# A change to a kernel

A Trainium2 kernel in raw Bass. Each change is traced through the code before it is run; then its result is given, and at the end why.

## The inputs

From the reference program:

~~~python
D_MODEL = 1024
BATCH = 1
SEQ = 256
DEPTH = 2
CHUNK = 64
Q_BLOCK = 128
EPS = 1e-6
N_A_LAYERS = DEPTH // 2
N_B_LAYERS = DEPTH - N_A_LAYERS
A_HEADS = 6
A_HEAD_DIM = 128
A_WIDTH = A_HEADS * A_HEAD_DIM
CONV_K = 4
B_HEADS = 6
QK_NOPE = 128
QK_ROPE = 64
V_HEAD = 128
Q_LORA = 256
KV_LORA = 256
B_WIDTH = B_HEADS * V_HEAD
ROPE_THETA = 10000.0
N_MEM = 256
MEM_HEADS = 4
MEM_HEAD_DIM = 64
MEM_WIDTH = MEM_HEADS * MEM_HEAD_DIM
D_FF = 2816
MIX_WIDTH = A_WIDTH + MEM_WIDTH
A_IN = 4 * A_WIDTH + 2 * A_HEADS + MEM_WIDTH
B_IN = Q_LORA + MEM_WIDTH
DEPTH_2 = 1
SSM_EXPAND = 2
SSM_D_INNER = SSM_EXPAND * D_MODEL
SSM_HEAD_DIM = 64
SSM_HEADS = SSM_D_INNER // SSM_HEAD_DIM
SSM_GROUPS = 8
SSM_HEADS_PER_GROUP = SSM_HEADS // SSM_GROUPS
SSM_STATE = 128
SSM_CONV = 4
SSM_CHUNK = 128
SSM_CONV_DIM = SSM_D_INNER + 2 * SSM_GROUPS * SSM_STATE
ATT_HEADS = 8
ATT_HEAD_DIM = 128
ATT_WIDTH = ATT_HEADS * ATT_HEAD_DIM
MOBA_BLOCK = 256
MOBA_TOPK = 3
N_BRANCHES = 2
LN_EPS = 1e-5
def setup_inputs(seed=0):
    out = dict(first_inputs(seed))
    for name, value in second_inputs(seed + 1).items():
        if name != "x":
            out[name + "_2"] = value
    for name, value in third_inputs(seed + 2).items():
        if name != "x":
            out[name + "_3"] = value
    return out
def setup_inputs(seed=0):
    import zlib
    import numpy as np
    out = dict(_drawn_inputs(seed))
    spreads = {}
    factors = {'mem_norm': 7.171,
     'b_q_norm': 6.995,
     'kv_in_norm': 4.39,
     'kv_lat_norm': 4.418,
     'ffn_norm_3': 6.903,
     'mix_norm_3': 22.776,
     'b_scale_3': 3.243}
    for name, (base, spread) in spreads.items():
        noise = np.random.default_rng([zlib.crc32(name.encode()), seed]).standard_normal(out[name].shape)
        drawn = base * np.exp(spread * noise) if base else spread * noise
        out[name] = __import__('jax').numpy.asarray(drawn.astype(out[name].dtype))
    for name, factor in factors.items():
        out[name] = (out[name] * factor).astype(out[name].dtype)
    return out
~~~

## The kernel

This version passes the check below. Parts that the changes do not touch are left out, as marked.

~~~python
from contextlib import ExitStack, contextmanager
import numpy as np
import concourse.bass as bass
from concourse import mybir
F32 = mybir.dt.float32
F32R = mybir.dt.float32r
I32 = mybir.dt.int32
ALU = mybir.AluOpType
ACT = mybir.ActivationFunctionType
AX_X = mybir.AxisListType.X
P = 128
D = 1024
T = 256
NT = T // P
DC = D // P
# ... lines 16 to 20 left out
LEAD = 3
# ... lines 22 to 30 left out
GRP = 8
HPG = 4
SH = GRP * HPG
SP_ = 64
AH = 8
# ... lines 36 to 77 left out
    def up(self, by=1):
        self.sent += by
        return self.sem, by
# ... lines 81 to 84 left out
        self.block = None
        self.wl = self.sb("weights_lo", [P, SLOTS, SLOT], F32R)
        self.raw = nc.alloc_sbuf_tensor_at("weights_raw", [P, SLOTS, SLOT], F32, offset=nc.sbuf_base - SLOTS * SLOT * 4)
        self.wh = self.sb("weights_hi", [P, SLOTS, SLOT], F32R)
# ... lines 89 to 91 left out
        self.hi = self.sb("input_hi", [P, DC, T], F32R)
        self.lo = self.sb("input_lo", [P, DC, T], F32R)
        self.acc = ctx.enter_context(nc.psum_tensor("acc", [P, 4, 512], F32))
        self.work = ctx.enter_context(nc.psum_tensor("work", [P, 4, 512], F32))
        self.root, self.rstd = self.sb("root", [P, 2 * NT]), self.sb("inverse_root", [P, T + NT])
        self.half = self.sb("half_inverse_root", [P, NT])
# ... lines 98 to 100 left out
        self.rounded = ctx.enter_context(nc.semaphore("weights_rounded"))
        self.split = ctx.enter_context(nc.semaphore("weights_split"))
        self.used = ctx.enter_context(nc.semaphore("weights_used"))
# ... lines 104 to 106 left out
        self.turned, self.fed_hi, self.fed = (self.lasting("input_" + s) for s in ("turned", "rounded", "split"))
        self.squared, self.rooted, self.inverse, self.spread, self.summed, self.ready = (
            self.lasting("input_" + s) for s in ("squared", "rooted", "inverse", "diagonal", "row_summed", "row_ready"))
        self.halved = self.lasting("input_inverse_halved")
        self.normed, self.rows_loaded, self.centred, self.scaled = (
            self.lasting(s) for s in ("residual_normed", "gain_rows_loaded", "residual_centred", "residual_scaled"))
        self.items, self.landing = [], []
        self.issued = self.n_rounded = self.n_split = 0
        self.taken = 0
# ... lines 116 to 122 left out
    def c(self, name):
        a, b = CONSTS[name]
        return self.const[:, a:b]
# ... lines 126 to 134 left out
    def stage(self, items=0, join=False):
        first = self.taken
        self.taken += items
        if not join:
            self.close()
        if self.block is None:
            self.block = ExitStack()
            self.open = self.block.enter_context(self.nc.Block())
        yield self.open, first
        for s in self.semaphores.values():
            s.base, s.sent = s.base + s.sent, 0
# ... lines 146 to 155 left out
        _, kc, cols, _ = self.items[n]
        return self.raw[:, n % SLOTS, 0:kc * cols]
    def item(self, n):
        _, kc, cols, _ = self.items[n]
# ... lines 160 to 171 left out
    def round_weights(self, act, upto):
        upto = min(upto, self.taken + LEAD)
        while self.n_rounded < min(len(self.items), upto):
            n = self.n_rounded
            _, kc, cols, gain = self.items[n]
            raw, hi = self.raw_item(n), self.item(n)[0]
            act.wait_ge(self.landed[n % SLOTS].sem, self.landing[n])
            if gain is None:
                last = self.nc.scalar.activation(self.wh[:, n % SLOTS, 0:kc * cols], raw, ACT.Copy)
            else:
                g = self.g[gain[0]]
                for k in range(kc):
                    last = self.nc.scalar.activation(hi[:, k, :], raw[:, k * cols:(k + 1) * cols], ACT.Copy,
                                                     scale=g[:, gain[1] + k:gain[1] + k + 1])
            last.then_inc(self.rounded, 1)
            self.n_rounded += 1
    def split_weights(self, dve, upto):
        upto = min(upto, self.taken + LEAD)
        while self.n_split < min(len(self.items), upto):
            n = self.n_split
            _, kc, cols, gain = self.items[n]
            raw, hi, lo = self.raw_item(n), self.item(n)[0], self.item(n)[1]
            dve.wait_ge(self.rounded, n + 1)
            if gain is None:
                last = self.nc.vector.tensor_tensor(self.wl[:, n % SLOTS, 0:kc * cols], raw,
                                                    self.wh[:, n % SLOTS, 0:kc * cols].bitcast(F32), ALU.subtract)
            else:
                g = self.g[gain[0]]
                for k in range(kc):
                    last = self.nc.vector.scalar_tensor_tensor(
                        out=lo[:, k, :], in0=raw[:, k * cols:(k + 1) * cols], scalar=g[:, gain[1] + k:gain[1] + k + 1],
                        in1=hi[:, k, :].bitcast(F32), op0=ALU.mult, op1=ALU.subtract)
            last.then_inc(self.split, 1)
            self.n_split += 1
    def arrived(self, pe, n):
        pe.wait_ge(self.split, n + 1)
    def project(self, pe, n, out, pair, before=None):
        wh, wl = self.item(n)
        hi, lo = pair
        kc, cols = wh.shape[1], wh.shape[2]
        self.arrived(pe, n)
        parts = (cols + P - 1) // P
        if before is None:
            order = [(m, k) for m in range(parts) for k in range(kc)]
        else:
            order = [(m, k) for k0 in range(0, kc, 4) for m in range(parts) for k in range(k0, min(k0 + 4, kc))]
        for m, k in order:
            c = min(P, cols - m * P)
            o, ms = out[0:c, m * T:(m + 1) * T], slice(m * P, m * P + c)
            if m == 0 and before is not None:
                before(k)
            clear = k == 0 and (m % 2 == 0 or before is None)
            self.nc.tensor.matmul(o, wh[:, k, ms], hi[:, k, :], start=clear, stop=False, skip_group_check=True)
            self.nc.tensor.matmul(o, wh[:, k, ms], lo[:, k, :], start=False, stop=False, skip_group_check=True)
            last = self.nc.tensor.matmul(o, wl[:, k, ms], hi[:, k, :], start=False, stop=(k == kc - 1), skip_group_check=True)
        last.then_inc(self.used, 1)
    def accumulate(self, pe, n, pair, first, last_item):
        wh, wl = self.item(n)
        hi, lo = pair
# ... lines 231 to 245 left out
        wh, wl = self.item(n)
        hi, lo = pair
# ... lines 248 to 258 left out
        wh, wl = self.item(n)
        hi, lo = pair
# ... lines 261 to 272 left out
        wh, wl = self.item(n)
        hi, lo = pair
        t, half = q
        kc, ts, cols = wh.shape[1], slice(t * P, (t + 1) * P), slice(half * 512, (half + 1) * 512)
# ... lines 277 to 306 left out
        t, half = q
# ... lines 308 to 319 left out
class Feed:
    def __init__(self, K, src, order, gain=None, norm=False, row=False):
        self.K, self.src, self.order, self.gain, self.norm, self.row = K, src, order, gain, norm, row
        self.turns_left = 4
    def begin(self, ready, late=False):
        K = self.K
        self.late = late
        self.ready = ready
        self.n, K.feeds = K.feeds, K.feeds + 1
# ... lines 329 to 335 left out
    def turn(self, pe, i):
        K = self.K
        t, half = self.order[i]
        pe.wait_ge(*self.ready(i))
        if i >= 2:
            pe.wait_ge(*K.fed(4 * self.n + i - 1))
        for c in range(4):
            at = half * 512 + c * P
            last = K.nc.tensor.transpose(self.bank(i)[:, c * P:(c + 1) * P], self.src[:, t, at:at + P], K.c("ident"))
        last.then_inc(*K.turned.up())
        self.turns_left -= 1
    def round_quarter(self, act, i):
        K, nc = self.K, self.K.nc
        t, half = self.order[i]
        act.wait_ge(*K.turned(4 * self.n + i + 1))
        ts = slice(t * P, (t + 1) * P)
# ... lines 352 to 361 left out
        K, nc = self.K, self.K.nc
        t, half = self.order[i]
        dve.wait_ge(*K.fed_hi(4 * self.n + i + 1))
        ts = slice(t * P, (t + 1) * P)
# ... lines 366 to 376 left out
        K, nc = self.K, self.K.nc
# ... lines 378 to 388 left out
        K, nc = self.K, self.K.nc
# ... lines 390 to 395 left out
            nc.vector.tensor_tensor(K.diag[:, :, :], K.c("ident").unsqueeze(1).to_broadcast([P, NT, P]),
                                    self.rcol.unsqueeze(2).to_broadcast([P, NT, P]), ALU.mult).then_inc(*K.spread.up())
# ... lines 398 to 403 left out
        K = self.K
# ... lines 405 to 408 left out
        K = self.K
# ... lines 410 to 415 left out
    def await_part(self, pe, t, half):
        pe.wait_ge(*self.K.fed(4 * self.n + self.order.index((t, half)) + 1))
    def before_chunk(self, pe, k):
        if k == 0:
            while self.turns_left > (0 if self.late else 1):
                self.turn(pe, 4 - self.turns_left)
        if k == 2 and self.turns_left:
            self.turn(pe, 3)
        if k in (0, 4):
            for t in range(NT):
                self.await_part(pe, t, k // 4)
# ... lines 427 to 433 left out
        self.K, self.feed, self.order = K, feed, feed.order
    def begin(self):
        K = self.K
# ... lines 437 to 444 left out
        K, feed = self.K, self.feed
# ... lines 446 to 453 left out
        K, feed = self.K, self.feed
# ... lines 455 to 465 left out
class NormTail:
    early = False
    order = BY_TOKENS
    def __init__(self, K, feed, gain, bias=None):
        self.K, self.feed, self.rows = K, feed, [v for v in (gain, bias) if v is not None]
# ... lines 471 to 474 left out
        K = self.K
# ... lines 476 to 481 left out
        K = self.K
# ... lines 483 to 487 left out
    def scalar_part(self, act):
        K, nc, feed = self.K, self.K.nc, self.feed
# ... lines 490 to 498 left out
        K.round_weights(act, K.taken + 3)
        if feed:
            feed.square_rows(act)
# ... lines 502 to 507 stand in the diff
                K.add_quarter(dve, 2 * t + half, (t, half), self.quarter_at, last_item, alpha, scale_of)
                dve.wait_ge(*K.added(self.at + 2 * t + half + 1))
                nc.vector.bn_stats(K.stats[:, t, 6 * half:6 * half + 6], xt[:, halves[half]]).then_inc(*self.step.up())
# ... lines 511 to 528 left out
            for half in range(2):
                if self.shifted:
                    dve.wait_ge(*K.centred(self.centred_at + 2 * t + half + 1))
                nc.vector.scalar_tensor_tensor(out=xt[:, halves[half]], in0=xt[:, halves[half]], scalar=rstd,
                                               in1=self.rowbuf[:, 1 if self.shifted else 0, halves[half]], op0=ALU.mult,
                                               op1=ALU.add if self.shifted else ALU.mult).then_inc(*K.normed.up())
# ... lines 535 to 541 stand in the diff
class Input:
    def __init__(self, K, src, chunks=DC, pair=None):
        self.K, self.src, self.chunks = K, src, chunks
        self.hi, self.lo = pair or (K.hi, K.lo)
        self.before = 0
        self.rounded, self.split = K.count_of("source_rounded"), K.count_of("source_split")
# ... lines 548 to 561 left out
    def before_chunk(self, pe, k):
        pe.wait_ge(*self.split(k + 1))
# ... lines 564 to 579 left out
def plan_columns(K, w, c0, n, gain=None):
    for c in range(c0, c0 + n, FSTEP):
        K.columns(w, c, min(FSTEP, c0 + n - c), w.shape[0] // P, gain)
def load_inputs(K):
    nc, A = K.nc, K.A
    rows = K.ctx2.enter_context(K.fresh("vector_rows", [P, 4, P], F32))
    cleared, turned, copied = (K.count_of(s) for s in ("rows_cleared", "transposed", "copied"))
    first_constants, vectors_loaded = K.count_of("identity_loaded"), K.count_of("vectors_loaded")
    K.arrays_loaded = [K.lasting(f"{name}_loaded") for name in ("mem", "x")]
# ... lines 589 to 597 left out
    K.g, pieces, at = {}, [], 0
    for names, v in groups:
# ... lines 600 to 602 left out
        done = 0
# ... lines 604 to 635 left out
                last = nc.tensor.transpose(K.acc[:, 0, tile * P:(tile + 1) * P], rows[:, tile, :], K.c("ident"))
# ... lines 637 to 674 left out
def rms_norm(K, src, dst, gain, chunks=DC, squares=None):
    nc = K.nc
    squared, summed, rooted, inverse, normed = (K.count_of("norm_" + s) for s in
# ... lines 678 to 705 left out
def ffn(K, feed, tail, alpha=1.0, join=True):
    nc, norm = K.nc, feed.norm
    gated, gscaled, silued, hidden, hrounded, hsplit = (K.count_of(s) for s in (
        "gate_ready", "gate_scaled", "gate_silued", "hidden_ready", "hidden_rounded", "hidden_split"))
# ... lines 710 to 821 left out
def project_out(K, src, chunks, tail, alpha=1.0, inp=None):
    nc, passed = K.nc, inp
    inp = inp or Input(K, src, chunks=chunks)
    items = chunks // 2
    with ExitStack() as e, K.stage(items, join=passed is not None) as (block, n0):
# ... lines 827 to 870 left out
def project_features(K, src, chunks, dst, pair=None):
# ... lines 872 to 910 left out
    with K.stage(join=True) as (block, _):
# ... lines 912 to 917 left out
def project_jobs(K, jobs, inp=None, norm=False, scale=None, chunks_of=None, gated=None):
    nc = K.nc
    passed, scaled, multiplied = (K.count_of("projection_" + s) for s in ("passed_on", "scaled", "multiplied"))
    with ExitStack() as e:
        tmp = e.enter_context(K.fresh("projection", [P, 2, 2, T], F32)) if norm else None
        with K.stage(len(jobs), join=isinstance(inp, Feed)) as (block, n0):
# ... lines 924 to 991 left out
def project_tokens(K, dst_of, sizes, norm=False, func=ACT.Copy):
    nc = K.nc
    passed = K.count_of("projection_passed_on")
# ... lines 995 to 1026 left out
def project_conv(K, dst, taps, inp, norm=False, bias=None):
    nc = K.nc
    zeroed, raw, tap, silued = (K.count_of("conv_" + s) for s in ("zeroed", "raw_ready", "tap_added", "silued"))
# ... lines 1030 to 1033 left out
        with K.stage(items, join=isinstance(inp, Feed)) as (block, n0):
# ... lines 1035 to 1101 left out
def attend(K, heads, terms, v_of, out_of, scale, mask=None, width=P):
    nc = K.nc
    scored, scaled, maxed, negated, exped, inverse, normed, turned, turned_copied, mixed, copied = (
        K.count_of("attention_" + s) for s in ("scored", "scaled", "maxed", "negated", "exped", "inverse",
                                             "normed", "turned", "turned_copied", "mixed", "copied"))
# ... lines 1107 to 1708 left out
def latent_keys(K, x_in):
    nc = K.nc
    with ExitStack() as e:
# ... lines 1712 to 1721 left out
        passed = K.count_of("projection_passed_on")
        with K.stage(NH // 2) as (block, n0):
# ... lines 1724 to 1727 left out
            def _(pe):
                inp.before_chunk(pe, 1)
                for i in range(NH // 2):
                    wh, wl = K.item(n0 + i)
# ... lines 1732 to 1741 left out
                    for t in range(NT):
                        for j in range(2):
                            for k in range(2):
                                o, ts = K.work[:, vb, t * T + j * P:t * T + (j + 1) * P], slice(t * P, (t + 1) * P)
# ... lines 1746 to 1768 left out
def latent_mixer(K, x_in):
    nc = K.nc
    with ExitStack() as e:
# ... lines 1772 to 1777 left out
        inp, projected = Input(K, cq, chunks=2), K.count_of("head_projected")
        W = P + ROPE
        passed = K.count_of("projection_passed_on")
        with K.stage(2) as (block, n0):
# ... lines 1782 to 1785 left out
            def _(pe):
                inp.before_chunk(pe, 1)
                for hh in range(NH):
                    wh, wl = K.item(n0 + hh // 3)
# ... lines 1790 to 1829 left out
def hybrid_attention(K, feed, dtT):
    nc, bg = K.nc, K.g["b_gate"]
    with ExitStack() as e:
        sb = lambda name, shape, dt=F32: e.enter_context(K.fresh(name, shape, dt))
        q, k, v = sb("q_att", [P, AH, T]), sb("k_att", [P, AH, T]), sb("v_att", [P, NT, D])
        gate = sb("att_gates", [P, DC, T])
# ... lines 1836 to 1863 stand in the diff
                        last = nc.tensor.matmul(K.work[:, 2 + h % 2, t * T:(t + 1) * T], q[:, h, t * P:(t + 1) * P], k[:, h, :],
                                                start=True, stop=True)
                    last.then_inc(*scored.up())
                def turn(h):
                    pe.wait_ge(*normed(2 * h + 2))
                    if h >= 2:
                        pe.wait_ge(*taken(h - 1))
                    for t in range(NT):
                        for kt in range(NT):
                            last = nc.tensor.transpose(K.acc[:, 2 + h % 2, kt * T + t * P:kt * T + (t + 1) * P],
                                                       p_[:, h % 2, t, kt * P:(kt + 1) * P], K.c("ident"))
                    last.then_inc(*turned.up())
                def mix(h):
                    pe.wait_ge(*taken(h + 1))
                    if h >= 2:
                        pe.wait_ge(*split(h - 1))
                    for kt in range(NT):
# ... lines 1881 to 1894 stand in the diff
                        pe.wait_ge(*passed(9 + g if g < 2 else 11 + g))
                    K.project_part(pe, GI + g, K.work[:, g % 2, :], (K.hi, K.lo), m)
                    if hs == 0:
# ... lines 1898 to 1914 left out
            def _(act):
# ... lines 1916 to 1918 left out
                def copy_turned(h):
                    act.wait_ge(*turned(h + 1))
                    if h >= 2:
                        act.wait_ge(*mixed(h - 1))
# ... lines 1923 to 1940 stand in the diff
                    for t in range(NT):
                        nc.scalar.activation(p_[:, hs % 2, t, :], s_[:, hs % 2, t, :], ACT.Exp, bias=st[:, hs % 2, 1, t:t + 1],
                                             accum_out=st[:, hs % 2, 2, t:t + 1]).then_inc(*exped.up())
                    if m == 1:
                        act.wait_ge(K.used, GI + g + 1)
                        nc.scalar.activation(gate[:, 2 * g:2 * g + 2, :], work(g % 2), ACT.Copy).then_inc(*passed.up())
                    if hs >= 1:
# ... lines 1948 to 1954 stand in the diff
                round_head(AH - 2)
                round_head(AH - 1)
                K.round_weights(act, OI + 1 + LEAD)
                for c in range(DC):
                    act.wait_ge(*passed(13 + c // 2))
                    nc.scalar.activation(gate[:, c, :], gate[:, c, :], ACT.Sigmoid, bias=bg[:, DC + c:DC + c + 1])\
                        .then_inc(*opened.up())
                for i in range(1, 4):
                    K.round_weights(act, OI + i + 1 + LEAD)
            @block.vector
# ... lines 1965 to 1976 stand in the diff
                        nc.vector.scalar_tensor_tensor(out=s_[:, b, :, :].rearrange("p t k -> p (t k)"), in0=K.work[:, 2 + b, :],
                                                       scalar=P ** -0.5, in1=K.c("causalmask"), op0=ALU.mult, op1=ALU.add)\
                            .then_inc(*scaled.up())
                        dve.wait_ge(*scaled(hs + 1))
# ... lines 1981 to 1983 left out
                    if 1 <= hs <= AH:
                        b = (hs - 1) % 2
                        dve.wait_ge(*exped(2 * hs))
                        nc.vector.reciprocal(st[:, b, 3, :], st[:, b, 2, :]).then_inc(*inverse.up())
                        dve.wait_ge(*inverse(hs))
# ... lines 1989 to 1996 stand in the diff
                        nc.vector.tensor_tensor(al[:, h, :], K.acc[:, h % 2, 0:T], ah[:, h, :].bitcast(F32), ALU.subtract)\
                            .then_inc(*split.up())
# ... lines 1999 to 2007 left out
def hybrid_conv(K, xbc, xdt, btok, dtT, dt, dt2, rowv, dskip, before):
# ... lines 2009 to 2011 left out
    da, acum, last_, edec, z, e_, u_, l_ = (dt2[:, i, :] for i in range(8))
    dtf = dt[:, :, :].rearrange("p t h -> p (t h)")
# ... lines 2014 to 2019 stand in the diff
        with K.stage(ITEMS, join=True) as (block, n0):
            @block.sync
            def _(sp):
                sp.wait_ge(*before)
                for i, row in enumerate((A["a_log_2"], A["dt_bias_2"])):
                    sp.dma_start(rowv[:, i, :], row.rearrange("(a h) -> a h", a=1).to_broadcast([P, SH])).then_inc(*loaded.up(16))
                with nc.allow_non_contiguous_dma(reason="one word per pair of heads"):
                    for j in range(2):
                        sp.dma_start(dskip[64 * j:64 * j + 64, :],
                                     A["d_skip_2"].rearrange("(a c j) -> a c j", a=1, j=2)[:, :, j].to_broadcast([64, 16]))\
                            .then_inc(*loaded.up(16))
# ... lines 2031 to 2050 stand in the diff
                        pe.wait_ge(*raw(i - 3))
                    K.project(pe, n0 + i, K.work[:, i % 4, :], (K.hi, K.lo))
                    if i == 0:
                        pe.wait_ge(*before)
                        for t in range(NT):
# ... lines 2056 to 2077 stand in the diff
                    act.wait_ge(K.used, n0 + i + 1)
# ... lines 2079 to 2085 stand in the diff
                        act.wait_ge(*tap(6 * (i - 1)))
                    nc.scalar.activation(pad[:, i % 2, :, 3:], K.work[:, i % 4, :].rearrange("p (m t) -> p m t", m=2), ACT.Copy)\
# ... lines 2088 to 2091 left out
                    if i == 2:
                        act.wait_ge(*loaded(64))
                        nc.scalar.activation(rowv[:, 0, :], rowv[:, 0, :], ACT.Exp).then_inc(*exps.up())
                        act.wait_ge(*vec(5))
                        nc.scalar.activation(e_, e_, ACT.Exp).then_inc(*exps.up())
# ... lines 2097 to 2120 stand in the diff
                for i in range(ITEMS):
                    K.split_weights(dve, n0 + i + 1 + LEAD)
                    dve.wait_ge(*raw(i + 1))
                    if i >= 2:
# ... lines 2125 to 2131 stand in the diff
                                                           op0=ALU.mult, op1=ALU.add).then_inc(*tap.up())
# ... lines 2133 to 2156 left out
                    if i == 4:
# ... lines 2158 to 2162 left out
                        nc.vector.scalar_tensor_tensor(
# ... lines 2164 to 2179 stand in the diff
    def before_chunk(self, pe, k):
        pe.wait_ge(*self.ready(k))
    def scalar_part(self, act):
# ... lines 2183 to 2189 stand in the diff
                                         "rows_summed", "normed", "rounded", "split", "gate_opened", "gate_mixed", "gate_added",
                                         "output_rounded", "output_split"))
    with ExitStack() as e:
        sb = lambda name, shape, dt=F32: e.enter_context(K.fresh(name, shape, dt))
        xhi = sb("y_hi", [P, 16, T], F32R)
# ... lines 2195 to 2201 stand in the diff
            @block.sync
# ... lines 2203 to 2248 left out
            def _(act):
                def round_group(g):
                    act.wait_ge(*normed(2 * g + 2))
                    nc.scalar.activation(xhi[:, 2 * g:2 * g + 2, :], xbc[:, 2 * g:2 * g + 2, :], ACT.Copy).then_inc(*rounded.up())
                def root(half):
                    act.wait_ge(*summed(4 * half + 4))
# ... lines 2255 to 2260 stand in the diff
                    if i >= 2:
                        act.wait_ge(*gated(i - 1))
                    nc.scalar.activation(zt[:, i % 2, :, :], K.work[:, i % 2, :].rearrange("p (m t) -> p m t", m=2), ACT.Silu)\
                        .then_inc(*silued.up())
# ... lines 2265 to 2290 left out
            def _(dve):
# ... lines 2292 to 2305 left out
                def norm_group(g):
                    dve.wait_ge(*rowed(g // 2 + 1))
                    for c in (2 * g, 2 * g + 1):
                        nc.vector.scalar_tensor_tensor(
                            out=xbc[:, c, :], in0=xbc[:, c, :], scalar=K.g["ssm_norm"][:, c:c + 1],
                            in1=K.work[:, 2 + (g // 2) % 2, (g % 2) * T:(g % 2 + 1) * T], op0=ALU.mult, op1=ALU.mult)\
                            .then_inc(*normed.up())
                def split_group(g):
# ... lines 2314 to 2319 stand in the diff
                        inverted(0)
# ... lines 2321 to 2338 left out
                for b in range(4):
# ... lines 2340 to 2344 left out
                    dve.wait_ge(*mixed(b + 1))
                    nc.vector.tensor_tensor(pairs(K.h, b), pairs(K.h, b), tmp[:, b % 2, :], ALU.add).then_inc(*added.up())
                    dve.wait_ge(*hi_ready(b + 1))
# ... lines 2348 to 2354 stand in the diff
        sb = lambda name, shape: e.enter_context(K.fresh(name, shape, F32))
        state = sb("ssm_state", [P, GRP, HPG * SP_])
        xdec = sb("x_dt_decayed", [P, 2, HPG, SP_])
# ... lines 2358 to 2361 left out
        rows_b, rows_s, mins, dexp, aexp, cbd, mdone, cdone, outs, ydone = (
# ... lines 2363 to 2371 stand in the diff
                        hs = slice(HPG * g, HPG * (g + 1))
# ... lines 2373 to 2384 left out
            def _(pe):
                def first(q):
                    t, g = q // GRP, q % GRP
                    ts = slice(t * P, (t + 1) * P)
# ... lines 2389 to 2394 left out
                    for r in range(HPG):
                        nc.tensor.matmul(K.work[:, q % 2, r * P:(r + 1) * P], dab[:, q % 2, r, :], K.c("tri128"),
# ... lines 2397 to 2402 stand in the diff
                    t, g = q // GRP, q % GRP
# ... lines 2404 to 2421 left out
            def _(dve):
                def take(q):
                    t, g = q // GRP, q % GRP
                    dve.wait_ge(*outs(q + 1))
                    for j in range(2):
                        y = xbc[:, 2 * g + j, t * P:(t + 1) * P]
                        last = nc.vector.scalar_tensor_tensor(out=y, in0=y, scalar=dskip[:, 2 * g + j:2 * g + j + 1],
                                                              in1=K.acc[:, q % 2, j * P:(j + 1) * P],
                                                              op0=ALU.mult, op1=ALU.add)
                    if t == 0:
                        last = nc.vector.tensor_copy(state[:, g, :], K.acc[:, 2 + q % 2, 0:HPG * SP_])
                    last.then_inc(*ydone.up())
# ... lines 2434 to 2460 left out
            def _(act):
                def spread(q):
                    t, g = q // GRP, q % GRP
                    if q >= 2:
                        act.wait_ge(*rows_s(q - 1))
# ... lines 2466 to 2471 stand in the diff
                    act.wait_ge(*mins(q + 1))
                    nc.scalar.activation(dec[:, q % 3, :, :], dec[:, q % 3, :, :], ACT.Exp).then_inc(*dexp.up())
                    if q >= GRP:
                        act.wait_ge(*outs(q - 1))
                        nc.scalar.activation(eA[:, q % 2, :, :].rearrange("p r l -> p (r l)"), K.work[:, q % 2, :], ACT.Exp)\
# ... lines 2477 to 2482 stand in the diff
        sb = lambda name, shape: e.enter_context(K.fresh(name, shape, F32))
        dtT = sb("dt_features", [SH, 1, T])
        before = hybrid_attention(K, x_in, dtT)
        xbc = sb("xbc", [P, 32, T])
        xlo = nc.alloc_sbuf_tensor_at("y_lo", [P, 16, T], F32R, offset=nc.sbuf_base - 32 * T * 4)
        inner = e.enter_context(ExitStack())
        sb = lambda name, shape: inner.enter_context(K.fresh(name, shape, F32))
        dt, xdt = sb("dt", [P, NT, SH]), sb("x_dt", [P, NT, 2 * D])
        btok = sb("b_tokens", [P, GRP, P])
# ... lines 2492 to 2501 stand in the diff
    with ExitStack() as e:
# ... lines 2503 to 2510 left out
        loaded, squared, rooted, turned, masked, step, mixed, gated = (K.count_of(s) for s in (
# ... lines 2512 to 2613 left out
def build(nc, A, out):
    with ExitStack() as ctx:
# ... lines 2616 to 2640 left out
        plan_ffn(K, A["ffn1_w_gate_2"], A["ffn1_w_up_2"], 0, 0, A["ffn1_w_down_2"], None)
# ... lines 2642 to 2652 stand in the diff
        plan_rows(K, A["w_o_2"])
# ... lines 2654 to 2731 left out
~~~

## The check

Each version is built for the chip and then run in the instruction-level simulator with its race detector on. The run must end, and the outputs must be finite and agree with the reference within bounds. A version can fail by a data race, a semaphore race, a deadlock, NaN or inf, wrong values, a read of memory that it has not written, or a refusal by the build. The simulator fills memory that was never written with NaN and refuses most reads of bytes that still belong to an earlier tile. The race detector takes semaphore waits and drains, with what follows from them, as order. Queue order serves between TensorE's matmuls and transposes, except in the row-tile case below; on another engine it does not order a compute instruction's write after an earlier compute instruction's read, whatever the distance. It also counts as data races, when nothing orders them, two engines on one PSUM bank and 32-partition quadrant, reads included; two matmuls from different row tiles of one tiling mode into one bank and quadrant; and two Pool instructions in which different Q7 cores both read or both write the same 16 partitions, the cores being counted from each operand's start partition. A wait on an engine's compute instruction covers its earlier compute instructions. Most reads of SBUF or PSUM bytes last written under another tensor's name are refused, padding included.

## Change 1, to the kernel above

~~~diff
--- before.py
+++ after.py
@@ -502,6 +502,7 @@
     def vector_part(self, dve, last_item, alpha, scale_of):
         K, nc, feed = self.K, self.K.nc, self.feed
         halves = [slice(0, 512), slice(512, 1024)]
+        K.split_weights(dve, K.taken + 2)
         for t in range(NT):
             xt, rstd, mean, var = K.x[:, t, :], K.rstd[:, T + t:T + t + 1], K.stats[:, t, 12:13], K.stats[:, t, 13:14]
             for half in range(2):
@@ -535,7 +536,6 @@
             if feed:
                 feed.split_quarter(dve, 2 * t)
                 feed.split_quarter(dve, 2 * t + 1)
-        K.split_weights(dve, K.taken + 2)
         if feed:
             feed.invert_root(dve)
         K.split_weights(dve, K.taken + 3)
@@ -1836,28 +1836,29 @@
         s_, p_, pT = (sb(name, [P, 2, NT, T]) for name in ("scores", "probs", "probs_turned"))
         st = sb("softmax_columns", [P, 2, 4, NT])
         ah, al = sb("attended_hi", [P, AH, T], F32R), sb("attended_lo", [P, AH, T], F32R)
-        passed, scored, scaled, maxed, negated, exped, inverse, normed, turned, taken, mixed, rounded, split, opened, gated = (
+        valued, passed, scored, scaled, maxed, negated, exped, inverse, normed, turned, taken, mixed, rounded, split, opened, gated = (
             K.count_of("hybrid_" + s) for s in (
-                "projected", "scored", "scaled", "maxed", "negated", "exped", "inverse", "normed", "turned",
+                "values", "projected", "scored", "scaled", "maxed", "negated", "exped", "inverse", "normed", "turned",
                 "turned_copied", "mixed", "attended_rounded", "attended_split", "gate_opened", "gated"))
         with K.stage(21, join=True) as (block, n0):
-            VI, GI, DI, OI = n0 + 8, n0 + 12, n0 + 16, n0 + 17
+            VI, QI, GI, DI, OI = n0, n0 + 4, n0 + 12, n0 + 16, n0 + 17
             work = lambda i: K.work[:, i % 4, :].rearrange("p (m t) -> p m t", m=2)
             @block.sync
             def _(sp):
                 K.load_weights(sp)
             @block.tensor
             def _(pe):
-                def tokens(j):
+                def tokens(j, t):
                     wh, wl = K.item(VI + j)
-                    K.arrived(pe, VI + j)
-                    for t in range(NT):
-                        o, ts = K.work[:, j % 4, t * T:(t + 1) * T], slice(t * P, (t + 1) * P)
-                        for c in range(DC):
-                            nc.tensor.matmul(o, K.hi[:, c, ts], wh[:, c], start=(c == 0), stop=False)
-                            nc.tensor.matmul(o, K.hi[:, c, ts], wl[:, c], start=False, stop=False)
-                            last = nc.tensor.matmul(o, K.lo[:, c, ts], wh[:, c], start=False, stop=(c == DC - 1))
-                    last.then_inc(K.used, 1)
+                    o, ts = K.work[:, 2 * t + j // 2, (j % 2) * T:(j % 2 + 1) * T], slice(t * P, (t + 1) * P)
+                    for c in range(DC):
+                        nc.tensor.matmul(o, K.hi[:, c, ts], wh[:, c], start=(c == 0), stop=False)
+                        nc.tensor.matmul(o, K.hi[:, c, ts], wl[:, c], start=False, stop=False)
+                        last = nc.tensor.matmul(o, K.lo[:, c, ts], wh[:, c], start=False, stop=(c == DC - 1))
+                    if t == NT - 1:
+                        last.then_inc(K.used, 1)
+                    elif j == 1:
+                        last.then_inc(*valued.up())
                 def scores(h):
                     pe.wait_ge(*(scaled(h - 1) if h >= 2 else passed(11 + h)))
                     for t in range(NT):
@@ -1881,14 +1882,21 @@
                         last = nc.tensor.matmul(K.acc[:, h % 2, 0:T], v[:, kt, h * P:(h + 1) * P], pT[:, h % 2, kt, :],
                                                 start=(kt == 0), stop=(kt == NT - 1))
                     last.then_inc(*mixed.up())
+                for t in range(NT):
+                    feed.turn(pe, 2 * t)
+                    feed.turn(pe, 2 * t + 1)
+                    for half in range(2):
+                        feed.await_part(pe, t, half)
+                    for j in range(2):
+                        K.arrived(pe, VI + j)
+                        tokens(j, t)
+                for j in (2, 3):
+                    K.arrived(pe, VI + j)
+                    tokens(j, 0)
+                    tokens(j, 1)
                 for i in range(8):
-                    if i >= 4:
-                        pe.wait_ge(*passed(i - 3))
-                    K.project(pe, n0 + i, K.work[:, i % 4, :], (K.hi, K.lo),
-                              (lambda c: feed.before_chunk(pe, c)) if i == 0 else None)
-                for j in range(4):
-                    pe.wait_ge(*passed(5 + j))
-                    tokens(j)
+                    pe.wait_ge(*passed((1, 3)[i] if i < 2 else i + 1))
+                    K.project(pe, QI + i, K.work[:, i % 4, :], (K.hi, K.lo))
                 for hs in range(8):
                     g, m = hs // 2, hs % 2
                     if m == 0:
@@ -1923,18 +1931,25 @@
                     nc.scalar.activation(pT[:, h % 2, :, :].rearrange("p k q -> p (k q)"), K.acc[:, 2 + h % 2, :], ACT.Copy)\
                         .then_inc(*taken.up())
                 K.round_weights(act, n0 + LEAD)
-                for i in range(12):
-                    K.round_weights(act, n0 + i + 1 + LEAD)
-                    act.wait_ge(K.used, n0 + i + 1)
-                    if i < 8:
-                        dst = (q if i < 4 else k)[:, 2 * (i % 4):2 * (i % 4) + 2, :]
-                    else:
-                        dst = v[:, :, (i - 8) * T:(i - 7) * T]
-                    nc.scalar.activation(dst, work(i), ACT.Copy).then_inc(*passed.up())
+                K.round_weights(act, VI + 1 + LEAD)
+                for p in range(2):
+                    for t in range(NT):
+                        if t == 0 and p == 0:
+                            act.wait_ge(*valued(1))
+                        else:
+                            K.round_weights(act, VI + 2 * p + 2 + LEAD)
+                            act.wait_ge(K.used, VI + 2 * p + 2)
+                        nc.scalar.activation(v[:, t, 2 * p * T:2 * (p + 1) * T], K.work[:, 2 * t + p, :], ACT.Copy)\
+                            .then_inc(*passed.up())
+                for i in range(8):
+                    K.round_weights(act, QI + i + LEAD)
+                    act.wait_ge(K.used, QI + i + 1)
+                    nc.scalar.activation((q if i < 4 else k)[:, 2 * (i % 4):2 * (i % 4) + 2, :], work(i), ACT.Copy)\
+                        .then_inc(*passed.up())
                 for hs in range(8):
                     g, m = hs // 2, hs % 2
                     if m == 0:
-                        K.round_weights(act, GI + g + 1 + LEAD)
+                        K.round_weights(act, GI + g + LEAD)
                     act.wait_ge(*negated(hs + 1))
                     if hs >= 2:
                         act.wait_ge(*turned(hs - 1))
@@ -1948,7 +1963,7 @@
                         copy_turned(hs - 1)
                     if hs >= 2:
                         round_head(hs - 2)
-                K.round_weights(act, DI + 1 + LEAD)
+                K.round_weights(act, DI + LEAD)
                 copy_turned(AH - 1)
                 act.wait_ge(K.used, DI + 1)
                 nc.scalar.activation(dtT[:, 0, :], K.work[0:SH, 0, 0:T], ACT.Copy).then_inc(*passed.up())
@@ -1965,12 +1980,10 @@
             def _(dve):
                 K.split_weights(dve, n0 + LEAD)
                 for i in range(12):
-                    K.split_weights(dve, n0 + i + 1 + LEAD)
+                    K.split_weights(dve, n0 + i + LEAD)
                 for hs in range(AH + 3):
                     if hs < AH:
                         b = hs % 2
-                        if b == 0:
-                            K.split_weights(dve, GI + hs // 2 + 1 + LEAD)
                         dve.wait_ge(*scored(hs + 1))
                         if hs >= 2:
                             dve.wait_ge(*exped(2 * (hs - 1)))
@@ -1989,8 +2002,10 @@
                         for t in range(NT):
                             nc.vector.tensor_scalar(p_[:, b, t, :], p_[:, b, t, :], st[:, b, 3, t:t + 1], None, ALU.mult)\
                                 .then_inc(*normed.up())
+                    if hs % 2 == 1 and hs < AH:
+                        K.split_weights(dve, GI + hs // 2 + LEAD)
                     if hs == AH:
-                        K.split_weights(dve, DI + 1 + LEAD)
+                        K.split_weights(dve, DI + LEAD)
                     if hs >= 3:
                         h = hs - 3
                         dve.wait_ge(*rounded(h + 1))
@@ -2014,6 +2029,7 @@
     zeroed, raw, tap, silued, vec, exps, small, summed, turned, copied = (K.count_of("conv_" + s) for s in (
         "zeroed", "raw_ready", "tap_added", "silued", "step", "exponentials", "dt_turned", "dt_summed", "x_turned", "x_copied"))
     ITEMS = 16
+    pair_of = lambda i: 8 + i if i < 4 else i - 4 if i < 12 else i
     with ExitStack() as e:
         pad = e.enter_context(K.fresh("conv_pad", [P, 2, 2, 3 + T], F32))
         summed_taps = e.enter_context(K.fresh("conv_sum", [P, 2, 2, T], F32))
@@ -2031,20 +2047,14 @@
                 K.load_weights(sp)
             @block.tensor
             def _(pe):
-                def turn_x(j):
-                    pe.wait_ge(*silued(j + 1))
-                    if j >= 3:
-                        pe.wait_ge(*copied(j - 2))
-                    for t in range(NT):
+                def turn(i):
+                    pe.wait_ge(*silued(i + 1))
+                    if i >= 3:
+                        pe.wait_ge(*copied(i - 2))
+                    for t in range(1 if i < 4 else NT):
                         for m in range(2):
-                            last = nc.tensor.transpose(K.acc[:, 1 + j % 3, t * T + m * P:t * T + (m + 1) * P],
-                                                       xbc[:, 2 * j + m, t * P:(t + 1) * P], K.c("ident"))
-                    last.then_inc(*turned.up())
-                def turn_b(j):
-                    pe.wait_ge(*silued(j + 1))
-                    pe.wait_ge(*copied(j - 2))
-                    for m in range(2):
-                        last = nc.tensor.transpose(K.acc[:, 1 + j % 3, m * P:(m + 1) * P], xbc[:, 2 * j + m, 0:P], K.c("ident"))
+                            last = nc.tensor.transpose(K.acc[:, 1 + i % 3, t * T + m * P:t * T + (m + 1) * P],
+                                                       xbc[:, 2 * pair_of(i) + m, t * P:(t + 1) * P], K.c("ident"))
                     last.then_inc(*turned.up())
                 for i in range(ITEMS):
                     if i >= 4:
@@ -2056,22 +2066,19 @@
                             last = nc.tensor.transpose(K.acc[:, 0, SH * t:SH * (t + 1)], dtT[:, 0, t * P:(t + 1) * P],
                                                        K.c("ident")[0:SH, 0:SH])
                         last.then_inc(*small.up())
-                    if i == 5:
+                    if i == 7:
                         pe.wait_ge(*vec(14))
                         nc.tensor.matmul(K.acc[:, 0, 0:NT * SH], K.c("tri128"), da, start=True, stop=True)
                         nc.tensor.matmul(K.acc[:, 0, NT * SH:2 * NT * SH], K.c("ones"), da, start=True, stop=True)\
                             .then_inc(*summed.up())
-                    if 6 <= i < 14:
-                        turn_x(i - 6)
-                    if i >= 14:
-                        turn_b(i - 6)
-                turn_b(10)
-                turn_b(11)
+                    if 3 <= i < 15:
+                        turn(i - 3)
             @block.scalar
             def _(act):
                 def silu(i):
                     act.wait_ge(*tap(6 * i + 6))
-                    nc.scalar.activation(xbc[:, 2 * i:2 * i + 2, :], summed_taps[:, i % 2, :, :], ACT.Silu).then_inc(*silued.up())
+                    c = 2 * pair_of(i)
+                    nc.scalar.activation(xbc[:, c:c + 2, :], summed_taps[:, i % 2, :, :], ACT.Silu).then_inc(*silued.up())
                 act.wait_ge(*before)
                 K.round_weights(act, n0 + LEAD)
                 for i in range(ITEMS):
@@ -2079,7 +2086,7 @@
                     if i >= 2:
                         act.wait_ge(*silued(i - 1))
                     for m in range(2):
-                        c = 2 * i + m
+                        c = 2 * pair_of(i) + m
                         nc.scalar.activation(summed_taps[:, i % 2, m, :], K.work[:, i % 4, m * T:(m + 1) * T], ACT.Identity,
                                              bias=bias[:, c:c + 1], scale=taps[3][:, c:c + 1])
                     if i >= 2:
@@ -2097,24 +2104,24 @@
                     if i == 3:
                         act.wait_ge(*vec(8))
                         nc.scalar.activation(l_, u_, ACT.Ln).then_inc(*exps.up())
-                    if i == 7:
+                    if i == 9:
                         act.wait_ge(*vec(17))
                         nc.scalar.activation(edec, edec, ACT.Exp).then_inc(*exps.up())
                 silu(ITEMS - 1)
             @block.vector
             def _(dve):
-                def take_x(j):
-                    dve.wait_ge(*turned(j + 1))
-                    for t in range(NT):
-                        last = nc.vector.tensor_tensor(
-                            xdt[:, t, 2 * j * P:2 * (j + 1) * P].rearrange("p (h i) -> p h i", i=SP_),
-                            K.acc[:, 1 + j % 3, t * T:(t + 1) * T].rearrange("p (h i) -> p h i", i=SP_),
-                            dt[:, t, 4 * j:4 * j + 4].unsqueeze(2).to_broadcast([P, 4, SP_]), ALU.mult)
+                def take(i):
+                    dve.wait_ge(*turned(i + 1))
+                    j, bank = pair_of(i), K.acc[:, 1 + i % 3, :]
+                    if i < 4:
+                        last = nc.vector.tensor_copy(btok[:, 2 * i:2 * i + 2, :].rearrange("p g n -> p (g n)"), bank[:, 0:2 * P])
+                    else:
+                        for t in range(NT):
+                            last = nc.vector.tensor_tensor(
+                                xdt[:, t, 2 * j * P:2 * (j + 1) * P].rearrange("p (h i) -> p h i", i=SP_),
+                                bank[:, t * T:(t + 1) * T].rearrange("p (h i) -> p h i", i=SP_),
+                                dt[:, t, 4 * j:4 * j + 4].unsqueeze(2).to_broadcast([P, 4, SP_]), ALU.mult)
                     last.then_inc(*copied.up())
-                def take_b(j):
-                    dve.wait_ge(*turned(j + 1))
-                    nc.vector.tensor_copy(btok[:, 2 * (j - 8):2 * (j - 7), :].rearrange("p g n -> p (g n)"),
-                                          K.acc[:, 1 + j % 3, 0:2 * P]).then_inc(*copied.up())
                 K.split_weights(dve, n0 + LEAD)
                 nc.vector.memset(pad[:, :, :, 0:3], 0.0).then_inc(*zeroed.up())
                 dve.wait_ge(*zeroed(1))
@@ -2125,7 +2132,7 @@
                         dve.wait_ge(*silued(i - 1))
                     for k in range(3):
                         for m in range(2):
-                            c, y = 2 * i + m, summed_taps[:, i % 2, m, :]
+                            c, y = 2 * pair_of(i) + m, summed_taps[:, i % 2, m, :]
                             if k:
                                 dve.wait_ge(*tap(6 * i + 2 * (k - 1) + m + 1))
                             nc.vector.scalar_tensor_tensor(out=y, in0=pad[:, i % 2, m, k:k + T], scalar=taps[k][:, c:c + 1], in1=y,
@@ -2164,16 +2171,15 @@
                             out=da.rearrange("p (t h) -> p t h", t=NT), in0=dt[:, :, :], scalar=-1.0,
                             in1=rowv[:, 0, :].unsqueeze(1).to_broadcast([P, NT, SH]), op0=ALU.mult, op1=ALU.mult)\
                             .then_inc(*vec.up())
-                    if i == 6:
+                    if i == 8:
                         dve.wait_ge(*summed(1))
                         nc.vector.tensor_copy(acum, K.acc[:, 0, 0:NT * SH]).then_inc(*vec.up())
                         nc.vector.tensor_copy(last_, K.acc[:, 0, NT * SH:2 * NT * SH]).then_inc(*vec.up())
                         dve.wait_ge(*vec(16))
                         nc.vector.tensor_tensor(edec, last_, acum, ALU.subtract).then_inc(*vec.up())
-                    if 7 <= i < 15:
-                        take_x(i - 7)
-                for j in range(8, 12):
-                    take_b(j)
+                    if 4 <= i:
+                        take(i - 4)
+        return copied(0), silued(0)
 class Passed:
     def __init__(self, ready, bank_free):
         self.ready, self.bank_free = ready, bank_free
@@ -2183,7 +2189,7 @@
         pass
     def vector_part(self, dve):
         pass
-def hybrid_gates(K, xbc, xlo):
+def hybrid_gates(K, xbc, xlo, before):
     nc, bg = K.nc, K.g["b_gate"]
     silued, gated, squared, summed, rooted, inverse, spread, rowed, normed, rounded, split, opened, mixed, added, hi_ready, lo_ready = (
         K.count_of("ssm_" + s) for s in ("z_silued", "z_gated", "squared", "columns_summed", "rooted", "inverse", "diagonals",
@@ -2195,7 +2201,7 @@
         gs, zt, sq = sb("ssm_gates", [P, DC, T]), sb("z_silu", [P, 2, 2, T]), sb("y_squares", [P, 2, 2, T])
         diag, col = sb("y_diagonals", [P, 2, 2 * NT, P]), sb("y_columns", [P, 2, GRP * NT])
         tmp = sb("gated", [P, 2, 2 * T])
-        with K.stage(20) as (block, n0):
+        with K.stage(20, join=True) as (block, n0):
             lo_done, mixed_done = lo_ready(0)[1], mixed(0)[1]
             GI, OI = n0 + 8, n0 + 12
             pairs = lambda v, b: v[:, 2 * b:2 * b + 2, :].rearrange("p c t -> p (c t)")
@@ -2255,6 +2261,7 @@
                     cols = slice(4 * NT * half, 4 * NT * (half + 1))
                     nc.scalar.activation(col[:, 0, cols], K.acc[:, 0, cols], ACT.Sqrt, bias=K.c("epsilon")[:, 1:2],
                                          scale=1.0 / (2 * P)).then_inc(*rooted.up())
+                act.wait_ge(*before)
                 for i in range(8):
                     K.round_weights(act, n0 + i + 1 + LEAD)
                     act.wait_ge(K.used, n0 + i + 1)
@@ -2314,6 +2321,7 @@
                     dve.wait_ge(*rounded(g + 1))
                     nc.vector.tensor_tensor(xlo[:, 2 * g:2 * g + 2, :], xbc[:, 2 * g:2 * g + 2, :],
                                             xhi[:, 2 * g:2 * g + 2, :].bitcast(F32), ALU.subtract).then_inc(*split.up())
+                dve.wait_ge(*before)
                 for i in range(8):
                     K.split_weights(dve, n0 + i + 1 + LEAD)
                     if i == 4:
@@ -2348,7 +2356,7 @@
                     nc.vector.tensor_tensor(pairs(K.lo, b), pairs(K.h, b), pairs(K.hi, b).bitcast(F32), ALU.subtract)\
                         .then_inc(*lo_ready.up())
         return Passed(lambda k: (lo_ready.sem, lo_done + k // 2 + 1), lambda b: (mixed.sem, mixed_done + b + 1))
-def state_space(K, xbc, xdt, btok, dt2, dskip):
+def state_space(K, xbc, xdt, btok, dt2, dskip, before):
     nc = K.nc
     da, acum, edec = dt2[:, 0, :], dt2[:, 1, :], dt2[:, 3, :]
     with ExitStack() as e:
@@ -2363,9 +2371,12 @@
             K.count_of("ssd_" + s) for s in ("rows_spread", "rows_summed", "minima", "decays", "row_exponentials",
                                            "cb_masked", "weights_ready", "c_decayed", "outputs", "taken"))
         NQ = NT * GRP
-        with K.stage() as (block, _):
+        x_taken, done = before
+        with K.stage(join=True) as (block, _):
             @block.gpsimd
             def _(pool):
+                pool.wait_ge(*x_taken)
+                pool.wait_ge(*done)
                 for q in range(NQ):
                     t, g = q // GRP, q % GRP
                     if t == 0:
@@ -2397,6 +2408,7 @@
                                          start=True, stop=True)
                     nc.tensor.matmul(K.work[:, 2 + q % 2, 0:P], xbc[:, 16 + g, ts], xbc[:, 24 + g, ts],
                                      start=True, stop=True).then_inc(*rows_s.up())
+                pe.wait_ge(*x_taken)
                 first(0)
                 first(1)
                 for q in range(NQ):
@@ -2466,6 +2478,7 @@
                     col = da[:, t * SH + HPG * g:t * SH + HPG * (g + 1)]
                     nc.scalar.activation(dab[:, q % 2, :, :], col.unsqueeze(2).to_broadcast([P, HPG, P]), ACT.Copy)\
                         .then_inc(*rows_b.up())
+                act.wait_ge(*x_taken)
                 spread(0)
                 spread(1)
                 for q in range(NQ):
@@ -2477,6 +2490,7 @@
                             .then_inc(*aexp.up())
                     if q + 2 < NQ:
                         spread(q + 2)
+        return ydone(0)
 def hybrid_mixer(K, x_in, tail):
     nc = K.nc
     with ExitStack() as e:
@@ -2492,10 +2506,10 @@
         dt2 = sb("dt_tmp", [P, 8, NT * SH])
         rowv = sb("ssm_rows", [P, 2, SH])
         dskip = sb("d_skip_columns", [P, 16])
-        hybrid_conv(K, xbc, xdt, btok, dtT, dt, dt2, rowv, dskip, before)
-        state_space(K, xbc, xdt, btok, dt2, dskip)
+        before = hybrid_conv(K, xbc, xdt, btok, dtT, dt, dt2, rowv, dskip, before)
+        before = state_space(K, xbc, xdt, btok, dt2, dskip, before)
         inner.close()
-        passed = hybrid_gates(K, xbc, xlo)
+        passed = hybrid_gates(K, xbc, xlo, before)
         project_out(K, None, DC, tail, alpha=ALPHA, inp=passed)
 def gating_mixer(K, x_in, tail):
     nc, A = K.nc, K.A
@@ -2642,11 +2656,13 @@
         w2 = A["w_in_2"]
         Z, XBC, DTC, Q = 0, 2 * D, 2 * D + 4 * D, 2 * D + 4 * D + SH
         G = Q + 3 * D
-        plan_columns(K, w2, Q, 3 * D)
+        plan_columns(K, w2, Q + 2 * D, D)
+        plan_columns(K, w2, Q, 2 * D)
         plan_columns(K, w2, G + D, D)
         plan_columns(K, w2, DTC, SH)
         plan_rows(K, A["w_att_out_2"])
-        plan_columns(K, w2, XBC, 4 * D)
+        for c, n in ((2 * D, D), (0, 2 * D), (3 * D, D)):
+            plan_columns(K, w2, XBC + c, n)
         plan_columns(K, w2, Z, 2 * D)
         plan_columns(K, w2, G, D)
         plan_rows(K, A["w_ssm_out_2"])
~~~

### Trace

1. The hunks, by function.
- NormTail `vector_part`: `split_weights(dve, K.taken + 2)` moves ahead of the token loop.
- `hybrid_attention`: new semaphore `valued`; V items come first (VI = n0, QI = n0+4); `tokens(j, t)` writes work bank 2t + j//2; the feed's turns are interleaved; act copies and round/split bounds are shifted.
- `hybrid_conv`: pairs permuted by `pair_of`; one `turn`/`take` pair; the sums move from i == 5/6/7 to 7/8/9; returns `copied(0), silued(0)`.
- `state_space`: joins the open block; waits on pool, pe and act; returns `ydone(0)`.
- `hybrid_gates`: joins; act and dve wait on `before`.
- Plan: V before Q and K; XBC in order 2D, 0, 3D.

2. Weight order. V's D columns are four items, Q and K eight, matching VI = n0 and QI = n0+4. The conv plan gives four items from 2D (pairs 8..11), eight from 0 (pairs 0..7), four from 3D (pairs 12..15). `pair_of(0)=8`, `pair_of(4)=0`, `pair_of(11)=7`, `pair_of(12)=12`. Taps, bias and xbc all use `pair_of(i)`. The counts agree.

3. Is the moved split needed, and does it close a cycle? PE runs turns 0 and 1, then `arrived` for VI and VI+1, before turns 2 and 3. Dve's `split_quarter` for t=1 needs turns 2 and 3, so items n0 and n0+1 must be split before the loop ends. The bound `K.taken + 2` covers exactly those two, at the top. It needs `rounded` at n0+2. Act's printed `round_weights(act, K.taken + 3)` follows lines 490 to 498, which are left out along with the enclosing stage's rounding. The comparable printed stage ends with `OI + i + 1 + LEAD`, which rounds ahead past its own items. The printed lines show no cycle; this rests on left-out lines.

4. V accumulation. tokens(0,0) and tokens(1,0) fill bank 0 halves 0 and 1; tokens(0,1), tokens(1,1) bank 2; j=2,3 banks 1 and 3. Does the second half's `start=True` spoil the first half? By the Trainium skill's PSUM page it clears bits, not data, and the first group has ended. `used` rises at t=1 for each j in order; `valued` rises once, at j=1, t=0. Act copies bank 0 after valued(1), bank 2 after used VI+2, banks 1 and 3 after used VI+4. Each destination `v[:, t, 2pT:2(p+1)T]` is 512 columns, as is its source.

5. Could Q overwrite V too early? `passed` 1..4 are banks 0, 2, 1, 3. Project 0 (bank 0) waits passed(1), project 1 (bank 1) passed(3), project 2 (bank 2) passed(3) covering 2, project 3 passed(4). Project 4 waits passed(5), the copy of project 0; project 7 waits passed(8). Scores(0) in bank 2 waits 11, the copy of project 6; scores(1) waits 12, so every K head is present. Gate 0 waits 9 (project 4's bank 0), gate 1 waits 10, gate 2 waits 13. All banks are free at those points. The feed's `bank(i)` body is left out.

6. Round/split bounds. Act rounds n0+4, 5, 7, then n0+7+i up to n0+14; dve splits n0+3 up to n0+14. PE at QI+i needs n0+5+i, which is available. At gates, dve after hs=1 splits n0+15, hs=3 n0+16, hs=5 n0+17, hs=7 n0+18. PE needs GI+2 (n0+15) at hs=4, GI+3 (n0+16) at hs=6, DI (n0+17) after. Act rounds n0+15 at hs=0, n0+16 at hs=2, n0+17 at hs=4, n0+18 at hs=6, each before dve asks. Dve at hs=8 asks n0+19, which act rounds right after its loop; act's last rounds in the loop need mixed(6), which needs split(4), given by dve at hs=6. No cycle appears.

7. Conv pipeline. PE at i=3 runs turn(0) after silued(1); turn(3) at i=6 waits copied(1), given by dve's take(0) at i=4. Take(0) waits turned(1) from PE i=3. Last: turn(11) at PE i=14, take(11) at dve i=15. Banks 1 + i%3 never meet bank 0's sums. PE i=7 waits vec(14), produced at dve i=4; dve i=8 waits summed(1); act i=9 waits vec(17). Take(4), the first to read dt, runs at i=8 after `vec(16)`, so dve's own write of dt is waited for. btok receives i=0..3 at slots 2i.

8. Return values. `return` stands outside the stage, whose exit adds `sent` to `base`, so copied(0) means total 12, silued(0) 16 and ydone(0) 16.

9. PE in `state_space` waits only x_taken, yet `first(0)` reads xbc[24], a C pair. Is silu(15) ordered? copied(12) follows dve's `silued(i - 1)` wait at i=15, giving 14. The later pairs: the first matmul reads dab, made by act's spread (`rows_b`) after silu(15) in act's stream; a wait on it covers earlier act work. The wait itself is in left-out lines, but dab's data needs it. The same covers act's reads of work.

10. Reused bytes. Conv's two buffers take 4144 + 4096 = 8240 bytes. The next tenant, `state`, takes 8192 (8·256·4), so `xdec` begins at 8192 and covers the last bytes of `conv_sum`, which silu(15) reads. Could act's spread write dab over bytes its own silu still reads? dab lies behind xdec, from 10240 on, outside the conv bytes. xdec is written by pool, which waits `done` = silued(16). `state` is written by dve after outs, which follows rows_b. This closes by the addresses.

11. Gates joined. Act and dve wait ydone(16) before writing the reused space; that covers PE's last outputs and what those waited for, including pool. PE itself has no new wait: its projects go to work banks 0 and 1, last read by act's `aexp` Exp and dve's row work; PE's last outputs consume the results of those reads, though the waits are left out. Acc writes come after dve's products.

12. Forecast: no printed line yields a fault. The riskiest new accesses are xdec over conv_sum, closed by `pool.wait_ge(*done)`, and the early split, whose matching rounding is left out. A pass is expected; a deadlock in the tail is the leading alternative.

Verdict before the run: it passes the check (chance of passing: 75 in 100).

### Result

The version passed the check.

## Why change 1 passed

A near version failed with a data race:

~~~text
RaceCondition: Single-core race (core 0)
WRITE(x_dt_decayed_119) without proper synchronization with prior op READ(conv_sum_117) which is Activation instruction #1015, but this WRITE is only synchronized with Activation instructions through #1013.
Prior Instruction I-16730 : ACT Activation wait:S[conv_tap_added]>=168 out=[dt.float32@xbc_109_set+7680:[[8192, 128], [1, 512]]] in=[dt.float32@conv_sum_117_set+512:[[1024, 128], [1, 512]], 0, 1, 0] func=ActivationFunctionType.Silu  update:S[conv_silued]++1
[cut]
~~~

From that version to this one:

~~~diff
--- before.py
+++ after.py
@@ -2180,5 +2180,5 @@
                     if 4 <= i:
                         take(i - 4)
-        return copied(0), exps(0)
+        return copied(0), silued(0)
 class Passed:
     def __init__(self, ready, bank_free):
@@ -2372,10 +2372,10 @@
                                            "cb_masked", "weights_ready", "c_decayed", "outputs", "taken"))
         NQ = NT * GRP
-        x_taken, decayed = before
+        x_taken, done = before
         with K.stage(join=True) as (block, _):
             @block.gpsimd
             def _(pool):
                 pool.wait_ge(*x_taken)
-                pool.wait_ge(*decayed)
+                pool.wait_ge(*done)
                 for q in range(NQ):
                     t, g = q // GRP, q % GRP
~~~

The joined stage drops the barrier between `hybrid_conv` and `state_space`, so buffers allocated there reuse conv bytes while Act may still read them. The tightest spot is `x_dt_decayed`. The conv buffers take 4144 + 4096 = 8240 bytes and `state` 8192. If the allocations are packed, `xdec` then starts inside the last 48 bytes of `conv_sum`; the message confirms that the two overlap.

`silu(15)` reads that slot, and it is Act's last conv instruction. Pool writes `xdec`, and in the passing version `pool.wait_ge(*done)` waits for all of `silued`, `silu(15)` included.

The near version returned `exps(0)`, whose last printed increment is the `edec` Exp at i == 9. That left only `x_taken` to order later Act work. DVE's last conv trip waits `silued(i - 1)` and `raw(i + 1)`, both earlier than `silu(15)`. The message names that instruction: the output offset 7680 = 30·256 is pair 15, the input offset 512 is slot 1, and Pool is ordered only through #1013, two instructions short of #1015.

The deciding rule is the check's: the write needs a wait that covers the earlier read. `silued` also covers the `edec` Exp, because a wait on an engine's compute instruction covers its earlier compute instructions.

The trace in hindsight. The forecast was right. Step 10 decided it: it computed 8240 against 8192, found `xdec` over the tail of `conv_sum`, named `silu(15)` as the reader and closed it with Pool's wait on `silued`. The near version's message names the same pair.

The totals in step 8 count this stage's increments only.

Step 3 rested on left-out rounding, step 9 on a left-out PE wait for `rows_b`, and step 11 on left-out waits around the work banks. The pass settles these doubts for the simulator: the early split does not deadlock, and no race is reported at the joined boundaries. The chip was not run.

To carry over. When two stages are joined and the second reuses the first's freed bytes, find the last compute instructions that read or write each overlapped byte and check that, unless an explicit drain orders them, what is waited for follows, directly or through another engine's wait, from an increment of that access or of a later compute instruction on its engine, not only from an earlier instruction there.
